# A change to a kernel

A Trainium2 kernel in raw Bass. Each change is traced through the code before it is run; then its result is given, and at the end why.

## The inputs

From the reference program:

~~~python
D_MODEL = 1024
BATCH = 1
SEQ = 256
DEPTH = 1
MIX_WIDTH = D_MODEL
MOBA_HEAD_DIM = 64
MOBA_WIDTH = MIX_WIDTH // 2
MOBA_HEADS = MOBA_WIDTH // MOBA_HEAD_DIM
MOBA_BLOCK = 256
MOBA_TOPK = 3
MOBA_Q_CHUNK = 64
GDN_HEAD_DIM = 128
GDN_WIDTH = MIX_WIDTH - MOBA_WIDTH
GDN_HEADS = GDN_WIDTH // GDN_HEAD_DIM
GDN_CONV = 4
GDN_CHUNK = 64
N_GROUPS = 4
EXPERTS_PER_GROUP = 8
EXPERT_TOPK = 2
EXPERT_FF = D_MODEL // 4
RMS_EPS = 1e-6
IN_SPLITS = (MOBA_WIDTH, MOBA_WIDTH, MOBA_WIDTH, 3 * GDN_WIDTH, GDN_WIDTH, GDN_HEADS, GDN_HEADS)
IN_PROJ_WIDTH = 3 * MOBA_WIDTH + 4 * GDN_WIDTH + 2 * GDN_HEADS
GRID_W = 64
CTX_LEN = 256
HEAD_DIM = 64
A_HEADS = 8
A_KV_HEADS = 2
A_WINDOW = 128
A_BLOCK = 128
B_HEADS = 8
NA_MAX_KH = 8
NA_KW = 16
NA_ROW_BLOCK = 2
A_WIDTH = A_HEADS * HEAD_DIM
A_KV_WIDTH = A_KV_HEADS * HEAD_DIM
B_WIDTH = B_HEADS * HEAD_DIM
MIX_WIDTH_2 = A_WIDTH + B_WIDTH
IN_COLS = A_WIDTH + 2 * A_KV_WIDTH + 3 * B_WIDTH
N_MOD = 6
ROPE_BASE = 10000.0
EPS = 1e-6
def setup_inputs(seed=0):
    out = dict(first_inputs(seed))
    for name, value in second_inputs(seed + 1).items():
        if name != "x":
            out[name + "_2"] = value
    return out
def setup_inputs(seed=0):
    import zlib
    import numpy as np
    out = dict(_drawn_inputs(seed))
    spreads = {}
    factors = {'gdn_norm': 3.549,
     'final_norm': 2.919,
     'b_mod_2': 3.455,
     'norm1_g_2': 6.725,
     'qn_a_2': 8.0,
     'kn_a_2': 8.0,
     'sink_a_2': 8.0,
     'qn_b_2': 8.0,
     'kn_b_2': 8.0,
     'rpb_b_2': 25.646,
     'on_a_2': 13.955,
     'on_b_2': 19.901,
     'norm2_g_2': 3.933}
    for name, (base, spread) in spreads.items():
        noise = np.random.default_rng([zlib.crc32(name.encode()), seed]).standard_normal(out[name].shape)
        drawn = base * np.exp(spread * noise) if base else spread * noise
        out[name] = __import__('jax').numpy.asarray(drawn.astype(out[name].dtype))
    for name, factor in factors.items():
        out[name] = (out[name] * factor).astype(out[name].dtype)
    return out
~~~

## The kernel

This version passes the check below. Parts that the changes do not touch are left out, as marked.

~~~python
from contextlib import ExitStack
import concourse.bass as bass
import numpy as np
from concourse import mybir
F32 = mybir.dt.float32
F32R = mybir.dt.float32r
I32 = mybir.dt.int32
ALU = mybir.AluOpType
ACT = mybir.ActivationFunctionType
AX = mybir.AxisListType.X
P = 128
T = 256
NB = T // P
D = 1024
KD = D // P
EPS = 1e-6
FIRST = 144
BIG = 1e30
MH, MD = 8, 64
# ... lines 20 to 28 left out
PASSES = NE // EPG
GRID = 64
AH, BH, HD = 8, 8, 64
CTX = 256
IN2 = 2304
FFN = 2816
NMOD = 6 * D // 512
SLOT = 2048
# ... lines 37 to 43 stand in the diff
def constants():
    cols, at = [], {}
    def put(name, a):
        full = np.zeros((P, a.shape[1]), np.float32)
        full[:a.shape[0]] = a
        at[name] = (sum(c.shape[1] for c in cols), a.shape[1])
        cols.append(full)
# ... lines 51 to 55 left out
    put("ones", np.ones((P, P)))
# ... lines 57 to 88 left out
ROWS = {}
# ... lines 90 to 92 left out
    ROWS[_name] = _n
    _n += _k
N_ROWS = _n
def two_blocks(nc, consts, where, i, out):
    with ExitStack() as ctx:
        def sb(name, shape, dt=F32):
            return ctx.enter_context(nc.sbuf_tensor(name, shape, dt))
        def sem(name):
            return ctx.enter_context(nc.semaphore(name))
        C = sb("consts", [P, consts.shape[1]])
        def c(name):
            a, n = where[name]
            return C[:, a:a + n]
# ... lines 106 to 108 left out
        with ExitStack() as place:
            for name, first, shape in (("hidden_parts", 2048, [P, 2, 2, 512]), ("unit_parts0", 8192, [P, 2, SLOT]),
                                       ("unit_parts1", 13824, [P, 2, SLOT]), ("column_parts", 17920, [P, 2, KD, T]),
                                       ("unit_parts2", 22016, [P, 2, SLOT])):
                if first > end:
                    place.enter_context(nc.sbuf_tensor(f"before_{name}", [P, first - end], F32))
# ... lines 115 to 119 left out
        vc = sb("vec_cols", [P, N_ROWS])
# ... lines 121 to 125 left out
        sink = sb("sinks", [P, AH])
# ... lines 127 to 129 left out
        def ar(a, *dims):
            n = int(np.prod(dims))
            v = arena[:, a:a + n]
            if len(dims) == 1:
                return v
            names = "abcd"[:len(dims)]
            return v.rearrange(f"p ({' '.join(names)}) -> p {' '.join(names)}", **dict(zip(names[1:], dims[1:])))
        hn, hT = ar(0, NB, D), ar(2048, KD, T)
# ... lines 138 to 154 left out
        gbc = ar(26788, 2, D)
        xslot = ar(0, 4, SLOT)
        h2, xT = ar(8192, NB, D), ar(10240, KD, T)
# ... lines 158 to 162 left out
        ffn_bc, fin_bc = ar(16896, D), ar(17920, D)
        rt = ar(18944, 1024)
        sqc = ar(14372, NB, D)
        hnc, hTc = ar(20004, NB, D), ar(22180, KD, T)
        cA = ar(24228, NB, 256)
        cB = ar(20004, NB, 1024)
# ... lines 169 to 179 stand in the diff
        kcaT, kcbT = ar(18688, 1, T), ar(18944, 4, T)
        bias = (ar(6144, BH, T), ar(2048, BH, T))
        t0, t1 = ar(12800, 512), ar(13312, 512)
        fhid, fsg = ar(6144, 2, 512), ar(7168, 2, 512)
        tabs = ar(13824, 4, NB, HD)
        grows = ar(17444, NB, 512)
        PSV = [ctx.enter_context(nc.psum_tensor(f"psv{n}", [P, 512], F32)) for n in range(3)]
        PSA = [ctx.enter_context(nc.psum_tensor(f"psa{n}", [P, 512], F32)) for n in range(3)]
        PSX = [ctx.enter_context(nc.psum_tensor(f"psx{n}", [P, 512], F32)) for n in range(2)]
        rpb_pad = nc.dram_tensor("rpb_pad", (BH, 1024), F32, kind="Internal").ap()
        out_sum_ready, out_sum_added = sem("out_sum_ready"), sem("out_sum_added")
        gained, route_gained, logits_ready, logits_taken = map(sem, ("gained", "route_gained", "logits_ready", "logits_taken"))
        s_ident, s_const, s_gain, s_gate, s_rows, s_small, s_wr = map(sem, ("s_ident", "s_const", "s_gain", "s_gate", "s_rows", "s_small", "s_wr"))
        s_x = [sem(f"s_x{b}") for b in range(NB)]
        s_ctx, s_fin_bc, s_ffn_bc, s_out = map(sem, ("s_ctx", "s_fin_bc", "s_ffn_bc", "s_out"))
        s_pad0, s_pad1, s_pad2, s_bias_rows, bias_done = map(sem, ("s_pad0", "s_pad1", "s_pad2", "s_bias_rows", "bias_done"))
        v_ready, v_free, a_ready, a_free = map(sem, ("v_ready", "v_free", "a_ready", "a_free"))
        mod_ready, mod_copied = sem("mod_ready"), sem("mod_copied")
        power_req, power_done, dve_chain, act_chain = map(sem, ("power_req", "power_done", "dve_chain", "act_chain"))
        moe_unit_used, moe_onehots_picked = sem("moe_unit_used"), sem("moe_onehots_picked")
        ctx_landed, ctx_ready, ctx_copied, rows_gained = map(sem, ("ctx_landed", "ctx_ready", "ctx_copied", "rows_gained"))
        unit_landed = [sem(f"unit_landed{n}") for n in range(NS)]
        expert_landed = [sem(f"expert_landed{n}") for n in range(MU)]
        unit2_landed = [sem(f"unit2_landed{n}") for n in range(NS)]
        squares_done, rows_normed, pad_done, silu_done, conv_done, qk_squares_done, qk_normed = map(
            sem, ("squares_done", "rows_normed", "pad_done", "silu_done", "conv_done", "qk_squares_done", "qk_normed"))
        log_decay_done, decay_rows_done, decay_exp_done, decay_arg_done, decay_done, csil_ready, csil_done, softplus_req, softplus_done = map(
            sem, ("log_decay_done", "decay_rows_done", "decay_exp_done", "decay_arg_done", "decay_done", "csil_ready", "csil_done", "softplus_req",
                  "softplus_done"))
        level_masked, moba_values_done, moba_values_copied = map(sem, ("level_masked", "moba_values_done", "moba_values_copied"))
        moba_max_done, moba_exp_done, moba_probs_done, delta_out_done, first_block_done, attention_added = map(
            sem, ("moba_max_done", "moba_exp_done", "moba_probs_done", "delta_out_done", "first_block_done", "attention_added"))
        route_exp_req, route_exp_done, chosen_done, trips_ready = map(
            sem, ("route_exp_req", "route_exp_done", "chosen_done", "trips_ready"))
        moe_onehots_done, moe_tokens_ready, moe_tokens_copied, moe_scatter_ready, moe_scatter_copied, moe_gate_up_done, moe_silu_done, moe_hidden_done, moe_hidden_turned, moe_hidden_copied, moe_down_done, moe_down_copied, moe_sums_ready, moe_sums_added = map(
            sem, ("moe_onehots_done", "moe_tokens_ready", "moe_tokens_copied", "moe_scatter_ready", "moe_scatter_copied", "moe_gate_up_done", "moe_silu_done", "moe_hidden_done", "moe_hidden_turned", "moe_hidden_copied", "moe_down_done",
# ... lines 216 to 223 stand in the diff
        ss = col[:, 0:2]
        rstd = col[:, 4:6]
        both_ss, both_rstd = col[:, 0:4], col[:, 4:8]
        gab = col[:, 8:24].rearrange("p (b n) -> p b n", b=NB)
        beta = col[:, 24:32].rearrange("p (b n) -> p b n", b=NB)
# ... lines 229 to 241 left out
        nm2 = col[:, 144:176]
        rs2 = col[:, 176:208]
        den = col[:, 208:240]
# ... lines 245 to 247 left out
        ss5, rs5 = col[:, 440:444], col[:, 448:452]
# ... lines 249 to 252 left out
        def unit512(lst, w, c0, ncols=512):
# ... lines 254 to 259 left out
        for c0 in (1536, 2048, 2560):
            unit512(pre, w_in, c0)
        pre.append((8, w_in[:, 3584:3592].rearrange("(k p) n -> p k n", p=P)))
        for c0 in (1024, 0, 512, 3072):
# ... lines 264 to 283 left out
        def load_expert_unit(sp, n, e0):
            v = mview(n).rearrange("p (e n) -> p e n", e=EPG)
            if n < KD:
                up_half, pair = divmod(n, 4)
                src = (w_gate, w_up)[up_half][bass.ds(e0, EPG), :, :].rearrange("e (p k) f -> p e (k f)", k=KD)
                sp.dma_start(v, src[:, :, pair * 2 * FF:(pair + 1) * 2 * FF]).then_inc(expert_landed[n], 32)
            else:
                half, fc = divmod(n - KD, 2)
# ... lines 292 to 300 left out
        for c0 in (0, 1280, 768, 1792):
            unit512(post, w_in2, c0)
# ... lines 303 to 305 left out
        for n in range(FP):
            unit512(post, wg2, n * 256, 256)
            unit512(post, wu2, n * 256, 256)
            post.append((D, wd2[n * 256:(n + 1) * 256, :].rearrange("(k p) n -> p k n", p=P)))
        def slot_view(n, ncols, src):
            k = src.shape[1]
            return ring[:, n % NS, 0:k * ncols].rearrange("p (k n) -> p k n", k=k)
# ... lines 313 to 319 stand in the diff
            b, kind, h = tiles2[n]
            return kind * 16 + b * 8 + h
        mlp = [(0, 0), (1, 0)]
        for n in range(FP):
            mlp += [(m, n + 1) for m in range(2) if n + 1 < FP] + [(2, n)]
# ... lines 325 to 330 left out
        at = {}
        freed, freed2 = [], []
        @block.tensor
        def _(pe):
# ... lines 335 to 338 left out
            nv = na = nu = 0
            def v_bank():
                nonlocal nv
                nv += 1
                if nv > 3:
                    pe.wait_ge(v_free, nv - 3)
                return PSV[(nv - 1) % 3]
            def a_bank():
                nonlocal na
                na += 1
                if na > 3:
                    pe.wait_ge(a_free, na - 3)
                return PSA[(na - 1) % 3]
# ... lines 352 to 367 left out
            def turn(src):
                for kp in range(KD // 2):
                    if kp % 2 == 0:
                        turn_pair(src, kp, v_bank()).then_inc(v_ready, 1)
# ... lines 372 to 381 left out
            pe.transpose(bank[:, 0:KD], rows[0:KD, :], ident[0:KD, 0:KD]).then_inc(v_ready, 1)
            keep_busy(6)
            pe.wait_ge(rows_normed, 1)
            turn(hn)
            pe.wait_ge(v_free, nv)
            pe.wait_ge(a_free, na)
# ... lines 388 to 421 left out
            def mod_sums(n):
                pe.wait_ge(mod_copied, n + 1)
                bank = v_bank()
                if n in MOD_GATES:
                    pe.matmul(bank[:], c("sumrow"), mod_part(n), start=True, stop=True).then_inc(v_ready, 1)
# ... lines 427 to 540 left out
            def moba_values(h, p_at):
# ... lines 542 to 546 left out
                vs = [v_nat[:, m, h * MD:(h + 1) * MD] for m in range(NB)]
# ... lines 548 to 618 left out
            out_units = (unit(2), unit(2))
# ... lines 620 to 773 left out
            pe.wait_ge(rows_normed, 4)
            turn(hnx)
            pe.wait_ge(v_free, nv)
            pe.wait_ge(a_free, na)
# ... lines 778 to 783 left out
            def turn_heads(src_of, heads):
                for cp in range(0, len(heads), 2):
# ... lines 786 to 789 left out
                    mm.then_inc(v_ready, 1)
            pe.wait_ge(qk2_normed, 1)
            turn_heads(lambda b, cc: pA[:, b, 512:640], [0])
            pe.wait_ge(qk2_normed, 2)
            turn_heads(lambda b, cc: cA[:, b, 0:128], [0])
            pe.wait_ge(qk2_normed, 3)
            turn_heads(lambda b, cc: pA[:, b, cc * P:(cc + 1) * P], [0, 1, 2, 3])
            pe.wait_ge(qk2_normed, 4)
            turn_heads(lambda b, cc: pB[:, b, 512 + cc * P:512 + (cc + 1) * P], [0, 1, 2, 3])
            pe.wait_ge(qk2_normed, 5)
            turn_heads(lambda b, cc: cB[:, b, cc * P:(cc + 1) * P], [0, 1, 2, 3])
            pe.wait_ge(qk2_normed, 6)
            turn_heads(lambda b, cc: pB[:, b, cc * P:(cc + 1) * P], [0, 1, 2, 3])
            pe.wait_ge(v_free, nv)
            pe.wait_ge(a_free, na)
            def scores2(p):
                steps = []
                for n in (2 * p, 2 * p + 1):
                    if n >= 4:
                        pe.wait_ge(exps2_done, n - 3)
                    b, kind, h = tiles2[n]
# ... lines 811 to 813 left out
                    if kind == 0:
                        r0, ch, kch, qT, kT, kcT = HD * (h // 4), h % 4, 0, qaT, kaT, kcaT
                        plain, masked = (0, P) if b == 0 else (P, 0)
                    else:
                        r0, ch, kch, qT, kT, kcT = HD * (h % 2), h // 2, h // 2, qbT, kbT, kcbT
                    q = qT[r0:r0 + HD, ch, b * P:(b + 1) * P]
                    keys, ckeys = kT[r0:r0 + HD, kch, :], kcT[r0:r0 + HD, kch, :]
# ... lines 821 to 825 left out
                    else:
                        st = [(bank[:, 0:T], q, keys, True, False),
                              (bank[:, 0:T], c("flip"), bias[b][:, h, :], False, True)]
                    steps.append(st + [(bank[:, T:2 * T], q, ckeys, True, True)])
                for two in zip(*steps):
                    for o_, l_, r_, first, last in two:
                        mm = pe.matmul(o_, l_, r_, start=first, stop=last)
# ... lines 833 to 869 stand in the diff
                    for kk in range(4):
                        mm = pe.transpose(bank[:, kk * P:(kk + 1) * P], src[:, b, (k0 + kk) * P:(k0 + kk + 1) * P], ident)
# ... lines 872 to 905 stand in the diff
            acc = (PSX[0], PSX[1], fv[0], fa[0])
            at["mlp"] = nu2
            GU = ((fv[1], fv[2]), (fa[1], fa[2]))
            def both_parts(bank, t_0, t_1):
                return bank[:].rearrange("p (m t) -> p m t", m=2)[:, :, t_0:t_1]
# ... lines 911 to 921 left out
            def up(n):
                for kind in range(2):
                    w = mlp_unit(kind, n)
                    for fc in range(2):
# ... lines 926 to 944 stand in the diff
                        pe.wait_ge(v_free, nv)
                        pe.wait_ge(a_free, na)
            def down(n):
                wd = mlp_unit(2, n)
# ... lines 949 to 960 left out
            for n in range(FP):
                freed2.extend([(lower_done, mlp.index((kind, n)) + 1) for kind in range(3)])
# ... lines 963 to 968 left out
        def _(sp):
# ... lines 970 to 978 left out
            for name, src in (("attn", v("attn_norm").rearrange("l (c p) -> (l c) p", p=P)),
# ... lines 980 to 988 left out
                r0 = ROWS[name]
                sp.dma_start(rows[r0:r0 + src.shape[0], :], src).then_inc(s_gain if name == "attn" else s_rows, 16)
# ... lines 991 to 997 left out
            for n, name in enumerate(("qn_a_2", "kn_a_2", "qn_b_2", "kn_b_2")):
                sp.dma_start(qkn[:, n, :], v(name).broadcast_to((P, HD))).then_inc(s_small, 16)
            sp.dma_start(sink[:], v("sink_a_2").broadcast_to((P, AH))).then_inc(s_small, 16)
            for which in range(2):
                c0 = (2 + 3 * which) * D
                sp.dma_start(gbc[:, which, :], v("b_mod_2")[:, c0:c0 + D].broadcast_to((P, D))).then_inc(s_gate, 16)
# ... lines 1004 to 1028 left out
            with sp.Fori(1, trips) as t:
# ... lines 1030 to 1032 left out
                c0 = sp.snap(first_column, min_val=CTX_C0, max_val=CTX_C0 + (PASSES - 1) * CTX_W)
                for n in range(MU):
                    expert_slot_free(n, t)
                    load_expert_unit(sp, n, e0)
                    if n == 3:
                        sp.dma_start(cw, ctx_columns(c0)).then_inc(ctx_landed, 16)
            for n, (ncols, src) in enumerate(post):
# ... lines 1040 to 1043 left out
                else:
                    sp.wait_ge(*freed2[n - NS])
# ... lines 1046 to 1053 left out
        def _(act):
            na = 0
            nch = 0
            def link(ins):
                nonlocal nch
                nch += 1
                ins.then_inc(act_chain, 1)
                act.wait_ge(act_chain, nch)
# ... lines 1062 to 1071 left out
            def turned(dst, scale=None, shift=None, pairs=(1, 3)):
                for kp in pairs:
                    bank = a_take()
                    for kk in range(2):
# ... lines 1076 to 1081 left out
                        else:
                            ins = act.activation(dst[:, k, :], b_, ACT.Identity, scale=scale[:, k:k + 1],
                                                 bias=shift[:, k:k + 1])
# ... lines 1085 to 1118 left out
            for n in range(4):
                bank = a_take()
                act.activation(sq[:, 2 * n:2 * n + 2, :], bank[:].rearrange("p (c t) -> p c t", c=2), ACT.Sqrt,
                               scale=(float(GD) if n < 2 else 1.0),
                               bias=(c("epsq") if n < 2 else c("epsk"))).then_inc(a_free, 1)
# ... lines 1124 to 1140 left out
            act.activation(DU[:], DU[:], ACT.Exp).then_inc(decay_done, 1)
            moba_inputs(2)
            moba_inputs(3)
            for b in range(NB):
                bank = a_take()
                act.activation(z[:, b, :], bank[:], ACT.Silu).then_inc(a_free, 1)
            def level_xy(n):
                for b in range(NB):
                    for dst in ([X] if 0 < n < LEVELS - 1 else []) + [Y]:
                        bank = a_take()
                        act.activation(dst[:, b, :, :], bank[:].rearrange("p (h j) -> p h j", h=GH),
                                       ACT.Copy).then_inc(a_free, 1)
            def moba_exp(h):
                act.wait_ge(moba_max_done, h + 1)
                if h >= 2:
                    act.wait_ge(v_ready, at["E", h - 2])
                for b in range(NB):
                    s0, n = b * P, (b + 1) * P
                    ins = act.activation(mE[:, h % 2, s0:s0 + n], mS[:, h % 2, s0:s0 + n], ACT.Exp,
                                         bias=mmax[:, 2 * (h % 2) + b:2 * (h % 2) + b + 1],
                                         accum_out=msum[:, 2 * (h % 2) + b:2 * (h % 2) + b + 1])
                ins.then_inc(moba_exp_done, 1)
            def x_moba(pair):
                act.wait_ge(moba_values_done, 2 * pair + 2)
                act.activation(mixT[:, pair, :], PSX[0][:, 0:T], ACT.Copy).then_inc(moba_values_copied, 1)
# ... lines 1166 to 1174 left out
            act.wait_ge(v_ready, at["E", MH - 1])
# ... lines 1176 to 1179 left out
            act.wait_ge(v_ready, at["Y"])
            for b in range(NB):
                act.activation(sqc[:, b, :], hnc[:, b, :], ACT.Square, accum_out=ss5[:, b:b + 1]).then_inc(squares_done, 1)
            act.wait_ge(out_sum_added, 2 * NB)
            squares(xres, h2)
            act.dma_start(ffn_bc, v("ffn_norm").broadcast_to((P, D))).then_inc(s_ffn_bc, 16)
            act.dma_start(fin_bc, v("final_norm").unsqueeze(0).broadcast_to((P, D))).then_inc(s_fin_bc, 16)
            turned(hTc, modA[:, 1, :], modT[:, 0:KD, 1], pairs=range(KD // 2))
            def a_out(dsts):
                for dst in dsts:
                    bank = a_take()
                    act.activation(dst, bank[:, 0:dst.shape[1]], ACT.Copy).then_inc(a_free, 1)
# ... lines 1192 to 1196 left out
            act.activation(ing[:], ing[:], ACT.Exp).then_inc(route_exp_done, 1)
# ... lines 1198 to 1222 left out
            for b in range(NB):
                act.wait_ge(gained, b + 1)
                act.activation(sqg[:, b, :], xgain[:, b, :], ACT.Square,
                               accum_out=both_ss[:, 2 + b:3 + b]).then_inc(squares_done, 1)
            x_mod(MOD_LAST)
            for b in range(NB):
                for r2 in range(2):
                    src = bass.AP(tensor=rpb_pad.tensor, offset=(7 - 2 * b - r2) * GRID,
                                  ap=[[1, GRID], [1024, BH], [1, T]])
                    act.dma_start(bias[b][GRID * r2:GRID * r2 + GRID], src).then_inc(s_bias_rows, 16)
            turned(hTx, modA[:, 0, :], modT[:, 0:KD, 0])
            act.wait_ge(first_block_done, NB)
            a_out([pA[:, b, 512:768] for b in range(NB)])
            for b in range(NB):
                bank = a_take()
                act.activation(pA[:, b, 0:512].rearrange("p (c v d) -> p v c d", c=4, v=2),
                               bank[:].rearrange("p (v c d) -> p v c d", c=4, v=2), ACT.Copy).then_inc(a_free, 1)
            a_out([pB[:, b, c0:c0 + 512] for c0 in (512, 0, 1024) for b in range(NB)])
            def turned_block(dst, b, scale, shift=None):
                bank = a_take()
                for kk in range(4):
                    k = 4 + kk
                    d_, b_ = dst[:, k, b * P:(b + 1) * P], bank[:, kk * P:(kk + 1) * P]
                    if shift is None:
                        ins = act.activation(d_, b_, ACT.Copy, scale=scale[:, k:k + 1])
# ... lines 1248 to 1280 stand in the diff
                act.wait_ge(unit2_landed[u_ % NS], 16 * (u_ // NS + 1))
# ... lines 1282 to 1296 stand in the diff
            for n in range(FP):
                behind = mlp_behind(n)
                for q in behind[:1]:
                    upper(q)
                for fc in range(2):
                    act.wait_ge(mlp_gate_summed, 2 * n + 1 + fc)
                    gate = fsg[:, n % 2, fc * T:(fc + 1) * T]
                    act.activation(gate, gate, ACT.Silu).then_inc(mlp_gate_done, 1)
# ... lines 1305 to 1307 left out
        def _(dve):
            nv = nch = nrs = nsq = 0
            vec = nc.vector
            def link(ins):
                nonlocal nch
                nch += 1
                ins.then_inc(dve_chain, 1)
                dve.wait_ge(dve_chain, nch)
            def v_take():
                nonlocal nv
                nv += 1
                dve.wait_ge(v_ready, nv)
                return PSV[(nv - 1) % 3]
            def rsqrt(src, dst, n, scale=None):
                nonlocal nrs
                vec.tensor_scalar(dst, src, 1.0 / n, EPS, ALU.mult, ALU.add).then_inc(power_req, 1)
                nrs += 1
                dve.wait_ge(power_done, nrs)
                if scale is not None:
                    link(vec.tensor_scalar(dst, dst, scale, None, ALU.mult))
# ... lines 1328 to 1343 left out
            def normed(src, dst):
# ... lines 1345 to 1350 left out
                ins.then_inc(rows_normed, 1)
            def heads(v, n=GH):
                return v.rearrange("p (h j) -> p h j", h=n)
            def spread(v, n):
                return v.unsqueeze(2).broadcast_to((P, v.shape[1], n))
            bank = v_take()
            vec.tensor_copy(vc[:, 0:KD], bank[:, 0:KD]).then_inc(v_free, 1)
# ... lines 1358 to 1361 left out
            def conv(n):
                dve.wait_ge(a_free, 2 + 2 * (n + 1))
# ... lines 1364 to 1392 left out
            def qk_norm1(n):
                dve.wait_ge(a_free, at["sums"] - 2 + 2 * n)
# ... lines 1395 to 1519 left out
            ov = o.rearrange("p b h j -> p (b h) j")
# ... lines 1521 to 1539 left out
            for m in range(2 * NB):
                half, b = divmod(m, 2)
                dve.wait_ge(out_sum_ready, m + 1)
                xv = xres[:, b, half * 512:half * 512 + 512]
# ... lines 1544 to 1633 left out
            with dve.Fori(0, trips) as t:
# ... lines 1635 to 1642 left out
                c0 = dve.snap(first_column, min_val=0, max_val=(PASSES - 1) * CTX_W)
                dve.wait_ge(ctx_ready, t + 1)
                vec.tensor_copy(cB[:, :, bass.ds(c0, CTX_W)],
                                PSA[0][:, 0:NB * CTX_W].rearrange("p (b n) -> p b n", b=NB)).then_inc(ctx_copied, 1)
# ... lines 1647 to 1650 left out
                for half in range(2):
                    for b in range(NB):
# ... lines 1653 to 1655 left out
                        xv = xres[:, b, half * 512:half * 512 + 512]
                        vec.tensor_tensor(xv, xv, mSc[b][:], ALU.add).then_inc(moe_sums_added, 1)
# ... lines 1658 to 1667 left out
            vec.scalar_tensor_tensor(both_rstd[:, 2:4], both_rstd[:, 0:2], EPS, both_ss[:, 2:4],
                                     ALU.mult, ALU.add).then_inc(power_req, 1)
            nrs += 1
            dve.wait_ge(power_done, nrs)
            for b in range(NB):
                ins = vec.tensor_scalar(hnx[:, b, :], xgain[:, b, :], both_rstd[:, 2 + b:3 + b], None, ALU.mult)
            ins.then_inc(rows_normed, 1)
# ... lines 1675 to 1692 left out
            def qk_norm(views, a_tiles, gain, rope, scale=None):
                nh = views[0].shape[1] // HD
                for b in range(NB):
                    if a_tiles is not None:
                        dve.wait_ge(a_free, a_tiles[b])
                    xv = views[b].rearrange("p (h d) -> p h d", h=nh)
# ... lines 1699 to 1702 left out
                for b in range(NB):
                    xv = views[b].rearrange("p (h d) -> p h d", h=nh)
# ... lines 1705 to 1709 left out
                    else:
                        link(vec.tensor_tensor(tt, xv, tabs[:, 2 * gain, b, :].unsqueeze(1).broadcast_to((P, nh, HD)),
                                               ALU.mult))
                        for u_ in range(2):
                            for w_ in range(2):
                                a_, o_ = 32 * u_ + 16 * w_, 32 * u_ + 16 * (1 - w_)
                                sn = tabs[:, 2 * gain + 1, b, a_:a_ + 16].unsqueeze(1).broadcast_to((P, nh, 16))
                                ins = vec.tensor_tensor(ta[:, :, a_:a_ + 16], xv[:, :, o_:o_ + 16], sn, ALU.mult)
                        link(ins)
                        ins = vec.tensor_tensor(xv, tt, ta, ALU.add)
                    if b == 0:
                        link(ins)
                ins.then_inc(qk2_normed, 1)
            qk_norm([pA[:, b, 512:640] for b in range(NB)], [at["proj2", 0, b] for b in range(NB)], 1, True)
            dve.wait_ge(qk2_normed, 1)
            qk_norm([cA[:, b, 0:128] for b in range(NB)], [at["ctx", 0, b] for b in range(NB)], 1, False)
            dve.wait_ge(qk2_normed, 2)
            qk_norm([pA[:, b, 0:512] for b in range(NB)], [at["proj2", 1, b] for b in range(NB)], 0, True, 0.125)
            dve.wait_ge(qk2_normed, 3)
            qk_norm([pB[:, b, 512:1024] for b in range(NB)], [at["proj2", 2, b] for b in range(NB)], 3, False)
            dve.wait_ge(qk2_normed, 4)
            qk_norm([cB[:, b, 0:512] for b in range(NB)], None, 3, False)
            dve.wait_ge(qk2_normed, 5)
            qk_norm([pB[:, b, 0:512] for b in range(NB)], [at["proj2", 3, b] for b in range(NB)], 2, False, 0.125)
            for dst, chunks in ((kaT, 1), (kcaT, 1), (qaT, 4), (kbT, 4), (kcbT, 4), (qbT, 4)):
                for cp in range(0, chunks, 2):
                    w_ = min(2, chunks - cp)
                    bank = v_take()
                    vec.tensor_copy(dst[:, cp:cp + w_, :],
                                    bank[:, 0:w_ * T].rearrange("p (k t) -> p k t", k=w_)).then_inc(v_free, 1)
            def turned_block(dst, b, scale, shift=None):
                bank = v_take()
                for k in range(4):
                    d_, b_ = dst[:, k, b * P:(b + 1) * P], bank[:, k * P:(k + 1) * P]
                    if shift is None:
                        ins = vec.tensor_scalar(d_, b_, scale[:, k:k + 1], None, ALU.mult)
# ... lines 1746 to 1778 stand in the diff
                    dve.wait_ge(scores2_done, n + 1)
                    src = SB[n % 4][:]
                    if kind == 0:
                        link(vec.tensor_reduce(mxt[:, n % 2:n % 2 + 1], src, AX, ALU.max))
                        vec.tensor_scalar(nm2[:, j:j + 1], mxt[:, n % 2:n % 2 + 1], sink[:, h:h + 1], -1.0,
# ... lines 1784 to 1816 stand in the diff
                dve.wait_ge(squares_done, nsq)
                rsqrt(ss[:, b:b + 1], rstd[:, b:b + 1], D)
                vec.tensor_scalar(hnx[:, b, :], xres[:, b, :], rstd[:, b:b + 1], None, ALU.mult).then_inc(rows_normed, 1)
            def lower(q):
                dve.wait_ge(upper_done, q + 1)
                kind, n = mlp[q]
                hi, lo = (unit_parts[q % 3][:, m, :] for m in range(2))
                vec.tensor_tensor(lo, slot_of(NPRE + at["mlp"] + 3 * n + kind), hi, ALU.subtract).then_inc(lower_done, 1)
            def split_columns(b):
                dve.wait_ge(v_free, nv)
                dve.wait_ge(a_free, at["h", b])
                hi, lo = (col_parts[:, m, :, b * P:(b + 1) * P] for m in range(2))
# ... lines 1829 to 1836 stand in the diff
            split_columns(0)
            lower(0)
            add_attention(1, 1)
            normed_block(1)
            lower(1)
            turned_block(h3T, 1, modA[:, 2, :], modT[:, 24:32, 0])
            split_columns(1)
            lower(2)
            GU = ((at["ffn"][0][1], at["ffn"][0][2]), (at["ffn"][1][1], at["ffn"][1][2]))
            def summed(dst, bank):
                return vec.tensor_reduce(dst, bank[:].rearrange("p (m t) -> p t m", m=2), AX, ALU.add)
# ... lines 1848 to 1868 left out
            for m in range(2 * NB):
                b, half = divmod(m, 2)
                tm = (t0, t1)[m % 2]
# ... lines 1872 to 1874 left out
                xv = xres[:, b, half * 512:half * 512 + 512]
                link(vec.tensor_tensor(tm, acc[m][:], gbc[:, 1, half * 512:half * 512 + 512], ALU.mult))
                vec.tensor_tensor(xv, xv, tm, ALU.add).then_inc(result_done, 1)
        @block.gpsimd
        def _(pool):
            nrs = 0
            pl = nc.gpsimd
            def power(dst):
                nonlocal nrs
                nrs += 1
                pool.wait_ge(power_req, nrs)
                pl.tensor_tensor(dst, dst, c("neghalf")[:, 0:dst.shape[1]], ALU.pow).then_inc(power_done, 1)
# ... lines 1887 to 1897 left out
            for n in range(LEVELS):
                if n == 0:
                    pool.wait_ge(v_free, at["BT"])
                if n >= 2:
                    pool.wait_ge(v_ready, at["W", n - 2])
# ... lines 1903 to 1918 left out
            for b in range(NB):
                mask = c("columns")[:, b * T:(b + 1) * T].unsqueeze(1).broadcast_to((P, BH, T))
                pl.tensor_tensor(bias[b], bias[b], mask, ALU.add).then_inc(bias_done, 1)
# ... lines 1922 to 1943 left out
~~~

## The check

Each version is built for the chip and then run in the instruction-level simulator with its race detector on. The run must end, and the outputs must be finite and agree with the reference within bounds. A version can fail by a data race, a semaphore race, a deadlock, NaN or inf, wrong values, a read of memory that it has not written, or a refusal by the build. The simulator fills memory that was never written with NaN and refuses most reads of bytes that still belong to an earlier tile.

## Change 1, to the kernel above

~~~diff
--- before.py
+++ after.py
@@ -37,7 +37,8 @@
 NS = 8
 MU = 12
 LEVELS = 7
-OUTPUTS_AT, SINK_AT, DIVIDE_AT, SQUARES_AT, NORM_AT = 19, 20, 22, 24, 26
+PAIRS_A = (0, 5, 1, 4, 2, 7, 3, 6)
+HEAD_POWERS = (12, 13)
 MOD_LEVELS, MOD_DELTA, MOD_ROUTE, MOD_LAST = (0, 1, 2, 3, 4, 5, 6), (7, 8, 9), 10, 11
 MOD_GATES = (4, 5, 10, 11)
 CTX_C0, CTX_W = 1280, 128
@@ -169,11 +170,10 @@
         cw = ar(10240, KD, CTX_W)
         hTx = ar(0, KD, T)
         E2, PT2 = ar(24740, 4, 512), ar(22052, 4, 512)
-        sqo = ar(14336, 2, 512)
-        oT, h3T = ar(2048, KD, T), ar(0, KD, T)
+        sqo = ar(4096, 4, 4, P)
+        oT, h3T = ar(0, KD, T), ar(0, KD, T)
         hnx = ar(4096, NB, D)
         xgain, sqg = ar(8192, NB, D), ar(10240, NB, D)
-        onat = ar(4096, NB, D)
         pA = ar(8192, NB, 768)
         pB = ar(9728, NB, 1536)
         qaT, kaT, qbT, kbT = ar(15360, 4, T), ar(16384, 1, T), ar(16640, 4, T), ar(17664, 4, T)
@@ -216,8 +216,9 @@
                   "moe_down_copied", "moe_sums_ready", "moe_sums_added"))
         scores2_done, exps2_done, turned2_done, probs2_copied, heads_squared = map(sem, ("scores2_done", "exps2_done", "turned2_done", "probs2_copied", "heads_squared"))
         upper_done, lower_done, columns_split = map(sem, ("upper_done", "lower_done", "columns_split"))
-        qk2_normed, max2_done, sink_req, sink_exp_done, values2_done, values2_copied, heads_divided = map(
-            sem, ("qk2_normed", "max2_done", "sink_req", "sink_exp_done", "values2_done", "values2_copied", "heads_divided"))
+        qk2_normed, max2_done, sink_exp_done, probs2_normed, values2_done, values2_copied = map(
+            sem, ("qk2_normed", "max2_done", "sink_exp_done", "probs2_normed", "values2_done", "values2_copied"))
+        sums2_ready, halves_ready, halves_added = map(sem, ("sums2_ready", "halves_ready", "halves_added"))
         mlp_gate_summed, mlp_up_summed = sem("mlp_gate_summed"), sem("mlp_up_summed")
         mlp_bank_ready, mlp_down_done, mlp_gate_done, mlp_hidden_done, mlp_sum_done, result_done, dbg = map(
             sem, ("mlp_bank_ready", "mlp_down_done", "mlp_gate_done", "mlp_hidden_done", "mlp_sum_done", "result_done", "dbg"))
@@ -313,7 +314,7 @@
         def value_trips(eng):
             return eng.value_load(trips_i[0:1, 1:2], min_val=PASSES, max_val=PASSES * ROUNDS)
         tiles2 = [(b, kind, h) for b in range(NB) for kind in range(2)
-                  for h in ((0, 4, 1, 5, 2, 6, 3, 7) if kind == 0 else range(8))]
+                  for h in (PAIRS_A if kind == 0 else range(8))]
         SB, TB = (PSA[0], PSA[1], PSA[2], PSV[2]), (PSV[0], PSV[1])
         NT = len(tiles2)
         def stat(n):
@@ -833,37 +834,41 @@
                         if two[0] is steps[0][-1]:
                             mm.then_inc(scores2_done, 1)
             def turn2(n):
-                pe.wait_ge(exps2_done, n + 1)
+                pe.wait_ge(probs2_normed, n + 1)
                 if n >= 2:
                     pe.wait_ge(probs2_copied, n - 1)
                 for m in range(4):
                     mm = pe.transpose(TB[n % 2][:, m * P:(m + 1) * P], E2[:, n % 4, m * P:(m + 1) * P], ident)
                 mm.then_inc(turned2_done, 1)
-            def values2(n):
-                pe.wait_ge(probs2_copied, n + 1)
-                b, kind, h = tiles2[n]
-                if n % 8 == 0 and n >= 16:
-                    pe.wait_ge(values2_copied, n // 8 - 1)
-                bank = PSX[n // 8 % 2]
-                if kind == 0:
-                    vs = [pA[:, m, 640 + HD * (h // 4):640 + HD * (h // 4) + HD] for m in range(2)]
-                    vs += [cA[:, m, 128 + HD * (h // 4):128 + HD * (h // 4) + HD] for m in range(2)]
-                else:
-                    vs = [pB[:, m, 1024 + h * HD:1024 + (h + 1) * HD] for m in range(2)]
-                    vs += [cB[:, m, 512 + h * HD:512 + (h + 1) * HD] for m in range(2)]
-                for m in range(4):
-                    mm = pe.matmul(bank[:, h * HD:(h + 1) * HD], PT2[:, n % 4, m * P:(m + 1) * P], vs[m],
-                                   start=(m == 0), stop=(m == 3))
-                mm.then_inc(values2_done, 1)
+            def values2(p):
+                steps = []
+                for n in (2 * p, 2 * p + 1):
+                    pe.wait_ge(probs2_copied, n + 1)
+                    b, kind, h = tiles2[n]
+                    if n % 8 == 0 and n >= 16:
+                        pe.wait_ge(values2_copied, n // 8 - 1)
+                    r0, c0 = HD * (h % 2), P * (h // 2)
+                    if kind == 0:
+                        vs = [pA[:, m, 640 + HD * (h // 4):640 + HD * (h // 4) + HD] for m in range(2)]
+                        vs += [cA[:, m, 128 + HD * (h // 4):128 + HD * (h // 4) + HD] for m in range(2)]
+                    else:
+                        vs = [pB[:, m, 1024 + h * HD:1024 + (h + 1) * HD] for m in range(2)]
+                        vs += [cB[:, m, 512 + h * HD:512 + (h + 1) * HD] for m in range(2)]
+                    steps.append([(PSX[n // 8 % 2][r0:r0 + HD, c0:c0 + P], vs[m], PT2[:, n % 4, m * P:(m + 1) * P])
+                                  for m in range(4)])
+                for m, two in enumerate(zip(*steps)):
+                    for o_, l_, r_ in two:
+                        mm = pe.matmul(o_, l_, r_, start=(m == 0), stop=(m == 3))
+                        if m == 3:
+                            mm.then_inc(values2_done, 1)
             for p in range(NT // 2 + 2):
                 if p < NT // 2:
                     scores2(p)
+                if p >= 2:
+                    values2(p - 2)
                 if 1 <= p <= NT // 2:
                     turn2(2 * p - 2)
                     turn2(2 * p - 1)
-                if p >= 2:
-                    values2(2 * p - 4)
-                    values2(2 * p - 3)
             def turn_block(src, b):
                 for take, ready, k0 in ((v_bank, v_ready, 0), (a_bank, a_ready, 4)):
                     bank = take()
@@ -872,34 +877,39 @@
                     mm.then_inc(ready, 1)
             out_units = [unit2(nu2 + m) for m in range(4)]
             nu2 += 4
+            halves = {(0, 0): (PSV[(nv + 2) % 3], PSA[(na + 2) % 3]), (0, 1): (PSV[nv % 3], PSA[na % 3]),
+                      (1, 0): (PSV[(nv + 1) % 3], PSA[(na + 1) % 3]), (1, 1): (PSX[0], PSX[1])}
+            at["halves"] = halves
+            def square_sums(k):
+                pe.wait_ge(heads_squared, k + 1)
+                for cc in range(4):
+                    mm = pe.matmul(PSX[0][:, 2 * k:2 * k + 2], sqo[:, k, cc, :], c("ones")[:, 0:2],
+                                   start=(cc == 0), stop=(cc == 3))
+                mm.then_inc(sums2_ready, 1)
             def project_out(b, half):
-                bank = v_bank()
-                for k in range(KD):
-                    mm = pe.matmul(bank[:], oT[:, k, b * P:(b + 1) * P], out_units[2 * half + k // 4][:, k % 4, :],
-                                   start=(k == 0), stop=(k == KD - 1))
-                mm.then_inc(v_ready, 1)
+                for kind in range(2):
+                    for k in range(4 * kind, 4 * kind + 4):
+                        mm = pe.matmul(halves[b, half][kind][:], oT[:, k, b * P:(b + 1) * P],
+                                       out_units[2 * half + k // 4][:, k % 4, :], start=(k % 4 == 0), stop=(k % 4 == 3))
+                    mm.then_inc(halves_ready, 1)
+            pe.wait_ge(values2_copied, 3)
+            for k in range(3):
+                square_sums(k)
+            project_out(0, 0)
+            project_out(0, 1)
+            square_sums(3)
+            pe.wait_ge(values2_copied, 4)
+            project_out(1, 0)
+            freed2.extend([(halves_ready, 6)] * 2)
             pe.wait_ge(rows_normed, 5)
-            turn_block(onat, 0)
-            pe.wait_ge(v_free, nv)
-            pe.wait_ge(a_free, na)
-            project_out(0, 0)
-            pe.wait_ge(rows_normed, 6)
-            turn_block(onat, 1)
-            o1_at = nv
-            project_out(0, 1)
-            pe.wait_ge(v_free, o1_at)
-            pe.wait_ge(a_free, na)
-            project_out(1, 0)
-            freed2.extend([(v_ready, nv)] * 2)
-            pe.wait_ge(rows_normed, 7)
             turn_block(hnx, 0)
             h0_at = nv
             at["h", 0] = na
+            pe.wait_ge(power_req, HEAD_POWERS[1])
             project_out(1, 1)
-            freed2.extend([(v_ready, nv)] * 2)
+            freed2.extend([(halves_ready, 8)] * 2)
             pe.wait_ge(v_free, h0_at)
             pe.wait_ge(a_free, na)
-            pe.wait_ge(values2_copied, 4)
             fv = [PSV[(nv + m) % 3] for m in range(3)]
             fa = [PSA[(na + m) % 3] for m in range(3)]
             at["ffn"] = fv, fa
@@ -926,19 +936,16 @@
                         pe.wait_ge((mlp_gate_summed, mlp_up_summed)[kind], 2 * n - 1 + fc)
                         hidden(w, GU[fc][kind], fc, 0, T).then_inc(mlp_bank_ready, 1)
             def up_first():
-                sums_at = nv
                 for b in range(NB):
                     pe.wait_ge(columns_split, b + 1)
                     for kind in range(2):
                         w = mlp_unit(kind, 0)
-                        if b == 0 and kind == 1:
-                            pe.wait_ge(v_free, sums_at)
                         for fc in range(2):
                             mm = hidden(w, GU[fc][kind], fc, b * P, (b + 1) * P)
                             if b == NB - 1:
                                 mm.then_inc(mlp_bank_ready, 1)
                         if b == 0 and kind == 0:
-                            pe.wait_ge(rows_normed, 8)
+                            pe.wait_ge(rows_normed, 6)
                             turn_block(hnx, 1)
                             at["h", 1] = na
                     if b == 0:
@@ -1248,33 +1255,29 @@
                     else:
                         ins = act.activation(d_, b_, ACT.Identity, scale=scale[:, k:k + 1], bias=shift[:, k:k + 1])
                 ins.then_inc(a_free, 1)
-            def sink_exp(b):
-                act.wait_ge(sink_req, b + 1)
-                act.activation(den[:, 8 * b:8 * b + 8], den[:, 8 * b:8 * b + 8], ACT.Exp).then_inc(sink_exp_done, 1)
-            def head_squares(b):
-                if b > 0:
-                    act.wait_ge(heads_squared, 2 * b)
-                for kind in range(2):
-                    act.wait_ge(heads_divided, 2 * b + kind + 1)
-                    act.activation(sqo[:, kind, :], onat[:, b, 512 * kind:512 * kind + 512],
-                                   ACT.Square, accum_out=ss5[:, 2 * b + kind:2 * b + kind + 1]).then_inc(heads_squared, 1)
-            for n in range(NT + 2):
+            def head_squares(k):
+                act.wait_ge(values2_done, 8 * (k + 1))
+                act.activation(sqo[:, k, :, :], PSX[k % 2][:].rearrange("p (c t) -> p c t", c=4),
+                               ACT.Square).then_inc(heads_squared, 1)
+            for n in range(NT + 5):
                 if n < NT:
                     act.wait_ge(max2_done, n + 1)
+                    b, kind, h = tiles2[n]
+                    if kind == 0:
+                        act.activation(den[:, stat(n):stat(n) + 1], sink[:, h:h + 1], ACT.Exp,
+                                       bias=nm2[:, stat(n):stat(n) + 1]).then_inc(sink_exp_done, 1)
                     if n >= 4:
                         act.wait_ge(turned2_done, n - 3)
                     act.activation(E2[:, n % 4, :], SB[n % 4][:], ACT.Exp, bias=nm2[:, stat(n):stat(n) + 1],
                                    accum_out=rs2[:, stat(n):stat(n) + 1]).then_inc(exps2_done, 1)
-                if n >= 2:
+                if 2 <= n < NT + 2:
                     m = n - 2
                     act.wait_ge(turned2_done, m + 1)
                     if m >= 4:
                         act.wait_ge(values2_done, m - 3)
                     act.activation(PT2[:, m % 4, :], TB[m % 2][:], ACT.Copy).then_inc(probs2_copied, 1)
-                if n == SINK_AT:
-                    sink_exp(0)
-                if n == SQUARES_AT:
-                    head_squares(0)
+                if n % 8 == 4 and n > 8:
+                    head_squares(n // 8 - 1)
             def upper(q):
                 kind, n = mlp[q]
                 u_ = at["mlp"] + 3 * n + kind
@@ -1282,15 +1285,10 @@
                 if q >= 3:
                     act.wait_ge(*mlp_used(q - 3))
                 act.activation(unit_parts[q % 3][:, 0, :], slot_of(NPRE + u_), ACT.Copy).then_inc(upper_done, 1)
-            sink_exp(1)
-            turned_block(oT, 0, vc[:, ROWS["on_a"]:ROWS["on_a"] + KD])
-            head_squares(1)
-            turned_block(oT, 1, vc[:, ROWS["on_a"]:ROWS["on_a"] + KD])
             act.wait_ge(values2_done, NT)
-            act.wait_ge(heads_squared, 2 * NB)
             upper(0)
             for b in range(NB):
-                act.wait_ge(attention_added, b + 1)
+                act.wait_ge(halves_added, 4 * b + 4)
                 act.activation(hnx[:, b, :], xres[:, b, :], ACT.Square, accum_out=ss[:, b:b + 1]).then_inc(squares_done, 1)
                 turned_block(h3T, b, modA[:, 2, :], modT[:, 24:32, 0])
                 upper(b + 1)
@@ -1746,33 +1744,31 @@
                     else:
                         ins = vec.tensor_scalar(d_, b_, scale[:, k:k + 1], shift[:, k:k + 1], ALU.mult, ALU.add)
                 ins.then_inc(v_free, 1)
+            def norm_probs(n):
+                b, kind, h = tiles2[n]
+                j = stat(n)
+                dve.wait_ge(exps2_done, n + 1)
+                total = rs2[:, j:j + 1]
+                if kind == 0:
+                    link(vec.tensor_tensor(total, total, den[:, j:j + 1], ALU.add))
+                link(vec.reciprocal(total, total))
+                vec.tensor_scalar(E2[:, n % 4, :], E2[:, n % 4, :], total, None, ALU.mult).then_inc(probs2_normed, 1)
             def outputs(k):
-                dve.wait_ge(values2_done, 8 * (k + 1))
-                vec.tensor_copy(onat[:, k // 2, 512 * (k % 2):512 * (k % 2) + 512], PSX[k % 2][:]).then_inc(values2_copied, 1)
-            def sink_arg(b):
-                vec.tensor_tensor(den[:, 8 * b:8 * b + 8], nm2[:, 8 * b:8 * b + 8], sink[:], ALU.add).then_inc(sink_req, 1)
-            def both(v, b):
-                return v.rearrange("p (k b h) -> p b k h", k=2, b=NB)[:, b]
-            def divide(b):
-                dve.wait_ge(exps2_done, 16 * (b + 1))
-                dve.wait_ge(sink_exp_done, b + 1)
-                link(vec.tensor_tensor(den[:, 8 * b:8 * b + 8], den[:, 8 * b:8 * b + 8], rs2[:, 8 * b:8 * b + 8], ALU.add))
-                link(vec.tensor_copy(den[:, 16 + 8 * b:24 + 8 * b], rs2[:, 16 + 8 * b:24 + 8 * b]))
-                link(vec.reciprocal(both(den, b), both(den, b)))
-                dve.wait_ge(values2_copied, 2 * (b + 1))
-                for kind in range(2):
-                    ov = onat[:, b, 512 * kind:512 * kind + 512].rearrange("p (h d) -> p h d", h=8)
-                    n = kind * 16 + b * 8
-                    vec.tensor_tensor(ov, ov, spread(den[:, n:n + 8], HD), ALU.mult).then_inc(heads_divided, 1)
+                b, kind = divmod(k, 2)
+                dve.wait_ge(heads_squared, k + 1)
+                for cc in range(4):
+                    row = ROWS["on_a"] + 4 * kind + cc
+                    ins = vec.tensor_scalar(oT[:, 4 * kind + cc, b * P:(b + 1) * P], PSX[k % 2][:, cc * P:(cc + 1) * P],
+                                            vc[:, row:row + 1], None, ALU.mult)
+                ins.then_inc(values2_copied, 1)
             def head_norm(b):
-                dve.wait_ge(heads_squared, 2 * (b + 1))
-                rsqrt(ss5[:, 2 * b:2 * b + 2], rs5[:, 2 * b:2 * b + 2], 512)
-                dve.wait_ge(heads_divided, 2 * (b + 1))
-                for kind in range(2):
-                    ov = onat[:, b, 512 * kind:512 * kind + 512]
-                    ins = vec.tensor_scalar(ov, ov, rs5[:, 2 * b + kind:2 * b + kind + 1], None, ALU.mult)
-                ins.then_inc(rows_normed, 1)
-            for n in range(NT + 4):
+                nonlocal nrs
+                dve.wait_ge(sums2_ready, 2 * (b + 1))
+                nrs += 1
+                assert nrs == HEAD_POWERS[b]
+                vec.tensor_scalar(rs5[:, 2 * b:2 * b + 2], PSX[0][:, 4 * b:4 * b + 4].rearrange("p (k c) -> p k c", c=2)[:, :, 0],
+                                  1.0 / 512, EPS, ALU.mult, ALU.add).then_inc(power_req, 1)
+            for n in range(NT + 5):
                 if n < NT:
                     b, kind, h = tiles2[n]
                     j = stat(n)
@@ -1784,33 +1780,27 @@
                                           ALU.max, ALU.mult).then_inc(max2_done, 1)
                     else:
                         vec.tensor_reduce(nm2[:, j:j + 1], src, AX, ALU.max, negate=True).then_inc(max2_done, 1)
-                if n % 8 == 3 and n > 8:
+                if 1 <= n <= NT:
+                    norm_probs(n - 1)
+                if n % 8 == 4 and n > 8:
                     outputs(n // 8 - 1)
-                if n == OUTPUTS_AT:
-                    dve.wait_ge(max2_done, 16)
-                    sink_arg(0)
-                if n == DIVIDE_AT:
-                    divide(0)
-                if n == NORM_AT:
-                    head_norm(0)
-            dve.wait_ge(max2_done, NT)
-            sink_arg(1)
-            turned_block(oT, 0, vc[:, ROWS["on_a"]:ROWS["on_a"] + KD])
-            divide(1)
-            head_norm(1)
+            head_norm(0)
             def add_attention(b, half):
-                bank = v_take()
                 xv = xres[:, b, half * 512:half * 512 + 512]
-                tm = (t0, t1)[half]
-                if b > 0:
-                    dve.wait_ge(attention_added, b)
-                vec.tensor_tensor(tm, bank[:], gbc[:, 0, half * 512:half * 512 + 512], ALU.mult).then_inc(v_free, 1)
-                dve.wait_ge(v_free, nv)
-                ins = vec.tensor_tensor(xv, xv, tm, ALU.add)
-                if half == 0:
-                    link(ins)
-                else:
-                    ins.then_inc(attention_added, 1)
+                gate = gbc[:, 0, half * 512:half * 512 + 512]
+                for kind in range(2):
+                    m = 4 * b + 2 * half + kind
+                    dve.wait_ge(halves_ready, m + 1)
+                    if m % 4 == 0:
+                        dve.wait_ge(power_done, HEAD_POWERS[b])
+                    if m >= 2:
+                        dve.wait_ge(halves_added, m - 1)
+                    tm = (t0, t1)[kind]
+                    link(vec.scalar_tensor_tensor(tm, at["halves"][b, half][kind][:], rs5[:, 2 * b + kind:2 * b + kind + 1], gate,
+                                                  ALU.mult, ALU.mult))
+                    if m > 0:
+                        dve.wait_ge(halves_added, m)
+                    vec.tensor_tensor(xv, xv, tm, ALU.add).then_inc(halves_added, 1)
             def normed_block(b):
                 nonlocal nsq
                 nsq += 1
@@ -1829,8 +1819,8 @@
                 link(vec.tensor_copy(hi, h3T[:, :, b * P:(b + 1) * P]))
                 vec.tensor_tensor(lo, h3T[:, :, b * P:(b + 1) * P], hi, ALU.subtract).then_inc(columns_split, 1)
             add_attention(0, 0)
-            turned_block(oT, 1, vc[:, ROWS["on_a"]:ROWS["on_a"] + KD])
             add_attention(0, 1)
+            head_norm(1)
             normed_block(0)
             add_attention(1, 0)
             turned_block(h3T, 0, modA[:, 2, :], modT[:, 24:32, 0])
~~~

### Trace

1. Hunks in order.
- Constants: the `*_AT` steps go; `PAIRS_A` and `HEAD_POWERS = (12, 13)` arrive.
- Arena: `sqo` becomes 4096..6144, `oT` moves to 0..2048, `onat` goes.
- Semaphores: `sink_req` and `heads_divided` go; `probs2_normed`, `sums2_ready`, `halves_ready`, `halves_added` arrive.
- `tiles2`: new head order for kind 0.
- PE loop: `turn2` waits on `probs2_normed`; `values2(p)` writes transposed [64, 128] outputs, two heads interleaved.
- PE projection: `square_sums` into `PSX[0]`, `project_out` into eight banks, new `rows_normed` counts.
- `up_first`: one `v_free` wait goes.
- ACT: per-tile sink exp, `head_squares(k)` from PSUM, `halves_added` waits.
- DVE: `norm_probs`, scaled `outputs`, asynchronous `head_norm`, new `add_attention`.

2. Arena overlap. `bias[1]` is 2048..4096 and `bias[0]` 6144..8192, both clear of `oT` and `sqo`. `hTx` shares 0..2048 with `oT`, but its projection reads precede the PE scores, and `outputs(0)` follows `values2_done` 8 through `heads_squared`. `hnx` block 0 (4096..5120) covers `sqo` k=0,1. ACT writes it after `halves_added` 4, hence after `halves_ready` 4, which trails `square_sums(0..2)` on PE. Block 1 covers k=2,3 and waits for `halves_added` 8, after `square_sums(3)`. Closed.

3. Does `h3T` overwrite `oT` while PE reads it? Block 0 writes columns 0..127 of each chunk, last read by `project_out(0,1)`, before `turn_block(hnx, 0)`. Block 1 follows `project_out(1,1)`. PE matmuls complete in program order, so these are ordered.

4. `values2` pairs. (0,5): `r0` 0 and 64, `c0` 0 and 256. (1,4), (2,7), (3,6), and kind 1's (0,1), also mix odd and even. Two groups are open in one bank with `start` at m=0, but rows 0..63 and 64..127 are separate quadrants, and the zero region is bank × quadrant (the Trainium skill, PSUM page). Later starts clear only bits of finished heads. Out is V^T·P^T; channel 64h+d lands at row 64(h%2)+d, chunk h//2, as the projection needs. Scores pairs still have `r0` 0 and 64, in different banks.

5. Probabilities. ACT writes `den` by exp(sink + nm2), then `E2` with `exps2_done`. Nobody waits for `sink_exp_done`; ScalarE is a strict FIFO, and the later instruction's completion count is what DVE awaits. `sink` was read by DVE for the same head before `max2_done`. DVE adds, takes the reciprocal (both linked), scales `E2` and increments `probs2_normed`. ACT's rewrite of a slot waits `turned2_done` n-3, which follows that scaling. Values are correct.

6. Cycle check, PE trip p. `scores2(p)` needs exps 2p-2; `values2(p-2)` needs copies 2p-2, from ACT trip 2p-1, which needs only turns from trip p-1 and `values2_done` 2p-6. `turn2(2p-1)` needs DVE `norm_probs(2p-1)` at trip 2p, whose scores this PE trip has issued. First: p=1 has no values. Middle, n=12: `head_squares(0)` needs `values2_done` 8, reached at PE trip 5; DVE issues max 12 and norm 11 before `outputs(0)`. n=16 needs `values2_copied` 1, given. Last: n=36 squares k=3 after PE trip 17. No cycle.

7. Projection banks. With nv0, na0 at that point, (0,0) uses index +2, (0,1) +0, (1,0) +1, and (1,1) uses `PSX`. PE has waited `probs2_copied` 32 and `probs2_normed` 32, so old readers of the `PSV` and `PSA` banks are done. `turn_block(hnx, 0)` takes index +0 after `rows_normed` 5, behind DVE's reads of (0,1). `turn_block(hnx, 1)` takes +1 after `rows_normed` 6. The removed `sums_at` wait is covered: kind 1's `GU` bank is +0, and `pe.wait_ge(v_free, h0_at)` plus `a_free` precede it. `halves_ready` 6 and 8 match the last uses of both unit pairs.

8. `add_attention`. m=0..7 matches PE's increment order. `tm` reuse waits m-1; the accumulation waits m; `rs5` waits `power_done` 12 or 13. `scalar_tensor_tensor` has one PSUM input and an SBUF gate: legal. Factoring the per-kind norm scale out of the projection is exact algebra. `HEAD_POWERS` against the count cannot be totalled, since earlier requests and the pool's order lie in left-out lines.

9. `PSX[0]` as sums bank. `square_sums(0..2)` waits `values2_copied` 3, so k=2 has been consumed. PE then runs `project_out(0,0)`, `project_out(0,1)` and `square_sums(3)`, whose only new wait is `heads_squared` 4. DVE's `head_norm(0)` waits `sums2_ready` 2 and reads `PSX[0][:, 0:4]`. Is that read ordered with PE's writes to columns 4:6 and 6:8? `sums2_ready` 2 says nothing of k=2 or k=3. PE waits on no DVE increment after that read: `power_req` 13 comes only before `project_out(1,1)`. The bytes differ, but bank and all quadrants are the same.

10. The Trainium skill (PSUM page) says a TensorE write and a VectorE read of one bank × quadrant collide even at disjoint columns, and must be guarded by bank. By usual timing sixteen 512-column matmuls precede k=3, so overlap is unlikely in time; but no wait forces it. `head_norm(1)` waits for all four sums and is guarded from `project_out(1,1)` by `power_req` 13.

11. Weighing. Slots, values, counts and cycles close. The remaining fault is the unordered `PSX[0]` read in `head_norm(0)` against `square_sums(2)` and `square_sums(3)`. It holds on every schedule as a missing order, though a detector that compares only bytes would accept it. The forecast is a PSUM bank conflict, held with moderate confidence.

Verdict before the run: it fails with a data race (chance of passing: 48 in 100).

### Result

The version failed with a data race.

~~~text
PsumBankConflict: PSUM bank conflict (core 0): DVE READ(psx0) and the earlier PE WRITE(psx0) both use PSUM bank 6, partitions 0-31, and nothing orders them: the earlier instruction is PE instruction #2233 and engine DVE is only synchronized with PE instructions through #2229.
Prior Instruction I-1968 :  PE Matmult out=[dt.float32@psx0_set+4:[[512, 128], [1, 2]]] in=[dt.float32@consts_set+400:[[3616, 128], [1, 2]], dt.float32@arena_set+5504:[[28836, 128], [1, 128]]] start_tensor_calc=False stop_tensor_calc=True tile_size=(128, 128) tile_position=(0, 0)  update:S[sums2_ready]++1
Current Instruction I-5304 : DVE TensorScalarPtr wait:S[sums2_ready]>=2 out=[dt.float32@small_set+448:[[512, 128], [1, 2]]] in=[dt.float32@psx0_set:[[512, 128], [2, 2]], 0.001953125, 0.000001] op0=AluOpType.mult reverse0=False op1=AluOpType.add reverse1=False apply_transpose=False is_tensor_scalar_addr=False is_scalar_tensor_tensor=False is_tensor_tensor_scan=False negate_second_output=False  update:S[power_req]++1
~~~

## Trying a fix

Steps 9 and 10 found it: DVE I-5304 is `head_norm(0)`, which passes at `sums2_ready` 2, ordered only through PE #2229, while #2233, writing `psx0` columns 4:6, is `square_sums(2)`. `square_sums(3)` is equally unordered; both need an order.

~~~diff
--- before.py
+++ after.py
@@ -898,4 +898,5 @@
             project_out(0, 0)
             project_out(0, 1)
+            pe.wait_ge(power_req, HEAD_POWERS[0])
             square_sums(3)
             pe.wait_ge(values2_copied, 4)
@@ -1764,5 +1765,5 @@
             def head_norm(b):
                 nonlocal nrs
-                dve.wait_ge(sums2_ready, 2 * (b + 1))
+                dve.wait_ge(sums2_ready, b + 3)
                 nrs += 1
                 assert nrs == HEAD_POWERS[b]
~~~

`head_norm(0)` now waits for three sums, and its read ends before `power_req` 12 lets PE start `square_sums(3)`. Block 1 still waits for four sums. No cycle appears: `head_norm(0)` needs only the first three sums and `outputs(3)`, which rests on ACT's squares. The assert ties 12 to this request. The new risk is a hidden second conflict or wrong values after this point; the traced banks and slots make that the smaller part. Chance of passing: 82 in 100.

The patched version passed the check.

The pass confirms that the two waits close the conflict and that the counts close without a cycle. No run tested either line alone, and the patched version was not run on a chip.

It cures the fault. `head_norm(0)` gives up reading before the third sum is done, and `square_sums(3)` gives up overlapping that read. The rest of the change stays, and the printed lines show no other place to mend.

## Why change 1 failed

The rule is on the PSUM page of the Trainium skill: a TensorE write and a VectorE read of one bank × quadrant must be ordered, whatever the columns.

Before the change, ACT summed the squares through `accum_out` into `ss5` in SBUF. PE wrote none of these sums into PSUM, so the head norm read no PSUM bank.

A chip is exposed too: the page reports error 1004 and wrong read data when such accesses overlap. Whether they overlap here depends on timing and was not run.

The trace in hindsight. The forecast was right. Steps 9 and 10 decided it, naming both k=2 and k=3; the message names k=2. That k=3 fails by itself was not run.

Step 9, "PE waits on no DVE increment after that read: `power_req` 13 comes only before `project_out(1,1)`", is false: `pe.wait_ge(rows_normed, 5)` comes earlier, though still after `square_sums(3)`, so the finding stands.

Step 6, "which needs only turns from trip p-1 and `values2_done` 2p-6", is false: that ACT trip first waits `max2_done` 2p, fed by scores of PE trip p-1. No cycle follows.

Step 8 left `HEAD_POWERS` open on left-out lines; the patched version's pass settles the counts for the build and simulator. Step 10's timing remark about k=3 was a guess.

To carry over. Where TensorE writes a PSUM bank that VectorE or ScalarE also reads, check that each such read is ordered, before or after, with every TensorE write to the same bank and quadrant, even at disjoint columns. Small results of several accumulation groups in one bank are a case in point.
